# A change to a kernel

A Trainium2 kernel in raw Bass. Each change is traced through the code before it is run; then its result is given, and at the end why.

## The inputs

From the reference program:

~~~python
D_MODEL = 1024
BATCH = 1
SEQ = 256
DEPTH = 2
N_MIXERS = 2
N_HEADS = 16
HEAD_DIM = D_MODEL // N_HEADS
BLOCK_Q = 128
POOL_WINDOWS = (2, 4, 8, 16)
N_POOL_GROUPS = len(POOL_WINDOWS)
POOL_GROUP = D_MODEL // N_POOL_GROUPS
D_FF = 2816
PLE_DIM = 256
EPS = 1e-6
N_MIXERS_2 = 3
HEAD_DIM_2 = 64
N_HEADS_2 = D_MODEL // HEAD_DIM_2
D_FF_2 = 4 * D_MODEL
ROPE_THETA = 10000.0
NORM_EPS = 1e-6
NEG_INF = -1e30
NSA_KV_GROUPS = 4
NSA_CMP_LEN = 32
NSA_CMP_STRIDE = 16
NSA_CMP_HIDDEN = 4 * HEAD_DIM_2
NSA_SEL_LEN = 64
NSA_TOP_N = 16
NSA_WINDOW = 512
NSA_SEL_QBLOCK = 32
NSA_FORCE_BONUS = 1000.0
FOX_QBLOCK = 128
SWA_KV_HEADS = 2
SWA_WINDOW = 128
BAND_QBLOCK = 128
N_LAYERS_A = len(range(0, DEPTH, N_MIXERS_2))
N_LAYERS_B = len(range(1, DEPTH, N_MIXERS_2))
N_LAYERS_C = len(range(2, DEPTH, N_MIXERS_2))
_drawn_inputs = setup_inputs
def setup_inputs(seed=0):
    out = dict(first_inputs(seed))
    for name, value in second_inputs(seed + 1).items():
        if name != "x":
            out[name + "_2"] = value
    return out
def setup_inputs(seed=0):
    import zlib
    import numpy as np
    out = dict(_drawn_inputs(seed))
    spreads = {}
    factors = {'q_norm': 4.208, 'k_norm': 4.619, 'norm_ple': 5.321}
    for name, (base, spread) in spreads.items():
        noise = np.random.default_rng([zlib.crc32(name.encode()), seed]).standard_normal(out[name].shape)
        drawn = base * np.exp(spread * noise) if base else spread * noise
        out[name] = jnp.asarray(drawn.astype(out[name].dtype))
    for name, factor in factors.items():
        out[name] = (out[name] * factor).astype(out[name].dtype)
    return out
~~~

## The kernel

This version passes the check below. Parts that the changes do not touch are left out, as marked.

~~~python
from contextlib import ExitStack
import numpy as np
import concourse.bass as bass
from concourse import mybir
P = 128
TOKENS, DM = 256, 1024
TT = TOKENS // P
KC = DM // P
HEADS, DH = 16, 64
PAIRS = HEADS // 2
SLOT_HEAD = (0, 2, 1, 3)
PAIRED_HALVES = [(0, False), (2, True), (3, True), (1, False), (2, False), (0, True), (3, False), (1, True)]
GROUPS = 4
HG = HEADS // GROUPS
# ... lines 15 to 45 left out
for _name, _n in [("ident", P), ("after_neg", P), ("ones_neg", 1), ("ones", 1),
                  ("mask", 2 * P), ("cmp_mask", TT * CPAD),
                  ("cmp_valid", TT), ("head_block", HG), ("pick", HEADS)]:
# ... lines 49 to 67 left out
GATES = 5888
# ... lines 69 to 73 left out
NSA_ROUND = [("slc", 0), ("win", 0), ("cmp", None), ("slc", 1), ("win", 1)]
NSA_JOBS = 4 * len(NSA_ROUND)
def nsa_job(n):
    i, thread = divmod(n, 2)
    br, pair = NSA_ROUND[i % len(NSA_ROUND)]
    return thread, 2 * (i // len(NSA_ROUND)) + thread, br, pair
POST = ("nsa", "fox", "mlp")
class Signal:
    def __init__(self, nc, ctx, name, free=0):
        self.sem = ctx.enter_context(nc.semaphore(name))
        self.free = free
        self.seen = {}
    def due(self, who, step=1, turn=None):
        v = self.seen.get(who, 0 if who == "pe" else self.free) + step
        self.seen[who] = v
        if turn is not None:
            v = v + turn.i * turn.each[self]
        return self.sem, v
# ... lines 92 to 94 left out
def network_kernel(nc, stream, x_in, consts_in, cols_in, p_in, count_in, table_in, out):
    f32, f32r = mybir.dt.float32, mybir.dt.float32r
    ALU, ACT, AX = mybir.AluOpType, mybir.ActivationFunctionType, mybir.AxisListType
# ... lines 98 to 106 left out
    with ctx:
# ... lines 108 to 118 left out
        X = sb("X", KC * TOKENS)
# ... lines 120 to 132 left out
        ps = ctx.enter_context(nc.psum_tensor("ps", [P, 8 * 512], f32))
        def bank(b, a=0, n=512):
            return ps[:, b * 512 + a:b * 512 + a + n]
# ... lines 136 to 154 left out
        def exps(n):
            o = NSA_EXP + n % 2 * 768
            return at(o, 512), at(o + 512, 256)
# ... lines 158 to 160 left out
        def two_banks(b):
            return ps[:, b * 512:(b + 2) * 512].rearrange("p (r x) -> p r x", r=2)
        def cmp_turned(thread):
            return at(NSA_WIN + thread * 256, 256)
# ... lines 165 to 176 left out
        def xs(c, n=1):
            return X[:, c * TOKENS:(c + n) * TOKENS]
# ... lines 179 to 205 left out
        nmax, rsum, coefs = stat[:, 80:96], stat[:, 96:112], stat[:, 112:128]
        cq = stat[:, 128:160]
        def S(name, free=0):
            return Signal(nc, ctx, name, free)
        cols_in_done, const_in, x_in_done = S("cols_in_done"), S("const_in"), [S(f"x_in_done{i}") for i in range(4)]
        piece_in, piece_hi, piece_lo = [S(f"piece_in{k}") for k in range(KC + 4)], S("piece_hi"), S("piece_lo")
        row_in, out_done = S("row_in"), S("out_done")
        raw_in = [S(f"raw_in{r}") for r in range(RAW)]
        hi_done, lo_done, unit_used = S("hi_done"), S("lo_done"), S("unit_used")
        x_ready, normed, squares_ready = S("x_ready"), S("normed"), S("squares_ready")
        copied_act, copied_dve, turned = S("copied_act"), S("copied_dve"), S("turned")
        post_rstd, rows_copied = S("post_rstd"), S("rows_copied")
        squares_added, sums_full = S("squares_added"), S("sums_full")
        var_ready, rstd_ready, rstd_full, rstd_read = S("var_ready"), S("rstd_ready"), S("rstd_full"), S("rstd_read")
        hT_full, hT_hi_done, hT_ready = S("hT_full"), S("hT_hi_done"), S("hT_ready")
        gu_full, scaled, silu_done, second_scaled = S("gu_full"), S("scaled"), S("silu_done"), S("second_scaled")
        rows_ready, rows_turned = S("rows_ready"), S("rows_turned")
        hid_ready, hid_hi_done, hid_split = S("hid_ready"), S("hid_hi_done"), S("hid_split")
        acc_full = S("acc_full")
        proj_full, proj_free = S("proj_full"), [S("proj_free0", 3), S("proj_free1", 3)]
        p_hi_done, p_ready, sg_ready = S("p_hi_done"), S("p_ready"), S("sg_ready")
        u_hi_done, pool_full, pooled = S("u_hi_done"), S("pool_full"), S("pooled")
        sq_ready, ssq_ready, rstdq_ready, qn_ready = S("sq_ready"), S("ssq_ready"), S("rstdq_ready"), S("qn_ready")
        qk_full, tr_act, tr_dve = S("qk_full"), S("tr_act"), S("tr_dve")
# ... lines 230 to 235 stand in the diff
        cos_done, rot_full, rope_done, dup_full, dup_act, taken, nsa_v = (
            S("cos_done"), S("rot_full"), S("rope_done"), S("dup_full"), S("dup_act"), S("taken"), S("nsa_v"))
        gate_exp, gates_turned, hid_exp, masks_ready = S("gate_exp"), S("gates_turned"), S("hid_exp"), S("masks_ready")
        gatesT_ready, hidT_full, hidcV_ready, hid_cmp = S("gatesT_ready"), S("hidT_full"), S("hidcV_ready"), S("hid_cmp")
        gates_ready, win_tmp, win_hi, win_ready = S("gates_ready"), S("win_tmp"), S("win_hi"), S("win_ready")
        hidc_ready, cmp_full, cmp_kv = S("hidc_ready"), S("cmp_full"), S("cmp_kv")
        c_taken, forget_hi, forget_split = S("c_taken"), S("forget_hi"), S("forget_split")
        fl_soft, c_full, c_ready = S("fl_soft"), S("c_full"), S("c_ready")
        qk_taken, v_taken = S("qk_taken"), S("v_taken")
        aside_done = S("aside_done")
        act_step, dve_step, pool_step, odd_done = S("act_step"), S("dve_step"), S("pool_step"), S("odd_done")
        split = {"act": 0, "dve": 0}
        blocks_done = {"pe": 0, "act": 0, "dve": 0}
        def all_of(who, sigs, n):
            for s in sigs:
# ... lines 251 to 280 left out
        def _(pe):
# ... lines 282 to 376 left out
            def spread(b):
                pe.wait_ge(*rstd_ready.due(me))
                for tok in range(TT):
                    mm = nc.tensor.matmul(bank(b, TOKENS + tok * P, P), rstd[:, tok:tok + 1].broadcast_to((P, P)), ident, start=True, stop=True, skip_group_check=True)
                mm.then_inc(rstd_full.sem, 1)
            def sums(s):
# ... lines 383 to 388 left out
                for tok in range(TT):
                    mm = nc.tensor.matmul(bank(7, tok * P, P), at(SQUARES + tok * P, P), K("ones").broadcast_to((P, P)), start=tok == 0, stop=True, skip_group_check=True)
# ... lines 391 to 505 left out
            def A(b0, h, a, n):
                return ps[:, b0 * 512 + h * 256 + a:b0 * 512 + h * 256 + a + n]
            def stick(s, u0):
# ... lines 509 to 515 left out
                def scores(g):
# ... lines 517 to 520 left out
                    for s, later in PAIRED_HALVES:
                        h = HG * g + SLOT_HEAD[s]
# ... lines 523 to 528 left out
                        else:
                            nc.tensor.matmul(A(3, s, 0, 256), head(KT, h, 0, P), head(QT, h), start=True, stop=True)
                    mm.then_inc(z_full.sem, 1)
                def after(g):
# ... lines 533 to 536 left out
                    for b in range(2):
                        nc.tensor.matmul(bank(b), K("after_neg"), nA[:, b * 512:(b + 1) * 512], start=True, stop=False, skip_group_check=True)
                        for s in (2 * b, 2 * b + 1):
                            nc.tensor.matmul(A(0, s, P, P), K("ones_neg").broadcast_to((P, P)), nB[:, s * P:(s + 1) * P], start=False, stop=True, skip_group_check=True)
# ... lines 541 to 545 left out
                def weighted(g):
# ... lines 547 to 550 left out
                    for pair in range(HG // 2):
                        for tile in range(TT):
                            for j in (2 * pair, 2 * pair + 1):
                                h, s = HG * g + j, SLOT_HEAD[j]
                                r, o = DH * (h % 2), STICK_HEADS[g] * 512 + pair * TOKENS
# ... lines 556 to 615 left out
            def fox(s, u0):
# ... lines 617 to 654 left out
                def scores(g):
# ... lines 656 to 658 left out
                    for s in range(HG):
                        h = HG * g + SLOT_HEAD[s]
                        pick = PICK[:, h:h + 1].broadcast_to((P, P))
                        nc.tensor.matmul(A(0, s, 0, 256), pick, FORGET, start=s % 2 == 0, stop=False, skip_group_check=True)
                        nc.tensor.matmul(bank(2, s * P, P), pick, FORGET[:, 0:P], start=s == 0, stop=False, skip_group_check=True)
                    for s, first in PAIRED_HALVES:
                        h = HG * g + SLOT_HEAD[s]
# ... lines 666 to 671 left out
                        else:
                            nc.tensor.matmul(A(0, s, 0, 256), head(QT, h, P, P), head(KT, h, 0, 256), start=False, stop=True, skip_group_check=True)
                    mm.then_inc(s_full.sem, 1)
                def transposed(g):
                    pe.wait_ge(*pB_ready.due(me))
                    pe.wait_ge(*pA_ready.due(me))
                    for s in range(HG):
                        sA, sB = at(s * 256, 256), at(1024 + s * P, P)
                        nc.tensor.transpose(A(0, s, 0, P), sB, ident)
                        nc.tensor.transpose(A(0, s, P, P), sA[:, 0:P], ident)
                        mm = nc.tensor.transpose(bank(2, s * P, P), sA[:, P:256], ident)
                    mm.then_inc(t_full.sem, 1)
                def weighted(g):
# ... lines 685 to 692 left out
                    for pair in range(HG // 2):
                        for tile in range(TT):
                            for j in (2 * pair, 2 * pair + 1):
                                h, s = HG * g + j, SLOT_HEAD[j]
                                r, o = DH * (h % 2), 3 * 512 + pair * TOKENS
                                v = at(QKV + 4096 + tile * DM + h * DH, DH)
                                if tile == 0:
                                    nc.tensor.matmul(ps[r:r + DH, o:o + TOKENS], v, tA[:, s * 256:(s + 1) * 256], start=pair == 0, stop=False, skip_group_check=True)
# ... lines 701 to 741 left out
            def nsa(s, u0):
# ... lines 743 to 805 left out
                def scores(n):
                    thread, g, br, pair = nsa_job(n)
# ... lines 808 to 819 left out
                    for r in range(2):
                        nc.tensor.matmul(bank(a + r, 0, 256), q_of(h + r, P), k_of(br, h + r, 256), start=True, stop=False, skip_group_check=True)
                    for r in range(2):
                        nc.tensor.matmul(bank(a + r, 256, P), q_of(h + r, 0), k_of(br, h + r, P), start=False, stop=False, skip_group_check=True)
                    mask = MASK_M.unsqueeze(1).broadcast_to((P, 2, P))
# ... lines 825 to 827 left out
                def transposed(n):
                    thread, g, br, pair = nsa_job(n)
                    a = 2 * thread
                    eA, eB = exps(n)
                    pe.wait_ge(*pA_ready.due(me))
                    if br == "cmp":
                        for qt in range(TT):
                            mm = nc.tensor.transpose(bank(a, 256 + qt * P, P), eA[:, qt * P:(qt + 1) * P], ident)
                    else:
                        pe.wait_ge(*pB_ready.due(me))
                        for r in range(2):
                            nc.tensor.transpose(bank(a, r * 256, P), eB[:, r * P:(r + 1) * P], ident)
                            nc.tensor.transpose(bank(a, r * 256 + P, P), eA[:, r * 256:r * 256 + P], ident)
                            mm = nc.tensor.transpose(bank(a + 1, r * P, P), eA[:, r * 256 + P:(r + 1) * 256], ident)
                    mm.then_inc(t_full.sem, 1)
                def weighted(n, then=None):
                    thread, g, br, pair = nsa_job(n)
                    step = 2 * (n // 10) + pair
# ... lines 846 to 849 left out
                    pe.wait_ge(nsa_v.sem, 1 if br == "slc" else 2)
                    if step:
                        pe.wait_ge(hT_ready.sem, heads_before + step)
# ... lines 853 to 855 left out
                    o = 7 * 512 + thread * TOKENS
                    for r in range(2):
                        h = HG * g + 2 * pair + r
                        rows = slice(DH * r, DH * r + DH)
                        nc.tensor.matmul(ps[rows, o:o + TOKENS], v_of(br, h, 0), tA[:, r * 256:(r + 1) * 256], start=br == "slc" and thread == 0, stop=False, skip_group_check=True)
                        nc.tensor.matmul(ps[rows, o + P:o + TOKENS], v_of(br, h, 1), tB[:, r * P:(r + 1) * P], start=False, stop=False, skip_group_check=True)
                def weighted_cmp(first, pair):
                    for thread in range(2):
                        g = first + thread
                        mm = nc.tensor.matmul(bank(7, thread * TOKENS, TOKENS), CMP_V[:, g * 256 + pair * P:g * 256 + (pair + 1) * P], cmp_turned(thread),
# ... lines 866 to 927 left out
                pe.wait_ge(gates_ready.sem, 1)
# ... lines 929 to 1018 left out
        def _(act):
# ... lines 1020 to 1031 left out
            def step(ins):
                ins.then_inc(act_step.sem, 1)
                act.wait_ge(*act_step.due(me))
# ... lines 1035 to 1058 left out
            def norm_rows(end, ahead, kind):
                split_to(end + ahead)
                for b in (0, 2, 1, 3):
# ... lines 1062 to 1065 left out
                    nc.scalar.activation(at(SQUARES + b * 512, 512), out_of(kind, b), ACT.Square, accum_out=row_squares[:, b:b + 1]).then_inc(squares_ready.sem, 1)
# ... lines 1067 to 1134 left out
            def stick(s, u0):
# ... lines 1136 to 1147 left out
                def logs(n):
# ... lines 1149 to 1153 left out
                    step(nc.scalar.activation(b, LOGW[n][1], ACT.Abs))
                    nc.scalar.activation(a, a, ACT.Exp, scale=-1.0)
                    step(nc.scalar.activation(b, b, ACT.Exp, scale=-1.0))
                    nc.scalar.activation(a, a, ACT.Ln, bias=1.0)
                    nc.scalar.activation(b, b, ACT.Ln, bias=1.0).then_inc(l_ready.sem, 1)
                def weights(n):
                    act.wait_ge(*warg_ready.due(me))
                    nc.scalar.activation(LOGW[n][0], LOGW[n][0], ACT.Exp)
                    nc.scalar.activation(LOGW[n][1], LOGW[n][1], ACT.Exp).then_inc(w_raw.sem, 1)
# ... lines 1163 to 1185 left out
                weights(0)
# ... lines 1187 to 1189 left out
                weights(1)
# ... lines 1191 to 1197 left out
                weights(2)
                transposed_high(1, STICK_HEADS[1])
                split_to(u0 + 15)
                weights(3)
# ... lines 1202 to 1206 left out
            def fox(s, u0):
# ... lines 1208 to 1210 left out
                step(nc.scalar.activation(LOG1P, LOGF, ACT.Abs))
                step(nc.scalar.activation(LOG1P, LOG1P, ACT.Exp, scale=-1.0))
                nc.scalar.activation(LOG1P, LOG1P, ACT.Ln, bias=1.0).then_inc(l_ready.sem, 1)
# ... lines 1214 to 1221 left out
                def exponentials():
                    act.wait_ge(*max_ready.due(me))
                    for s in range(HG):
                        for qt in range(TT):
                            e = at(s * 256, 256) if qt else at(1024 + s * P, P)
                            c, to = qt * HG + s, qt * HG + SLOT_HEAD[s]
                            ins = nc.scalar.activation(e, e, ACT.Exp, bias=nmax[:, c:c + 1], accum_out=rsum[:, to:to + 1])
                    ins.then_inc(p_done.sem, 1)
# ... lines 1230 to 1243 left out
                exponentials()
# ... lines 1245 to 1250 left out
                exponentials()
# ... lines 1252 to 1256 left out
                exponentials()
# ... lines 1258 to 1263 left out
                exponentials()
# ... lines 1265 to 1267 left out
            def nsa(s, u0):
                def copy_duplicates(kv):
                    for b in range(2):
                        act.wait_ge(*dup_full.due(me))
                        src = bank(4 + b).rearrange("p (g t) -> p g t", g=2)
                        dst = at(NSA_DUP + kv * 1024 + b * 512, 512).rearrange("p (g t) -> p g t", g=2)
                        nc.scalar.activation(dst[0:DH], src[0:DH], ACT.Copy)
                        nc.scalar.activation(dst[DH:P, :, 0:TOKENS - 1], src[DH:P, :, 1:TOKENS], ACT.Copy).then_inc(dup_act.sem, 1)
                def windows_high(kv):
                    if kv:
                        act.wait_ge(unit_used.sem, u0 + 9)
                    else:
                        act.wait_ge(*win_tmp.due(me))
                    nc.scalar.activation(hid_hi[:, 0:NWIN * 16], at(NSA_WIN + kv * 16 * NWIN, NWIN * 16), ACT.Copy).then_inc(win_hi.sem, 1)
                def values(branch, used, b):
                    act.wait_ge(unit_used.sem, used)
# ... lines 1284 to 1303 stand in the diff
                    if br == "cmp":
                        nc.scalar.activation(cmp_turned(thread), bank(2 * thread, 256, 256), ACT.Copy).then_inc(tA_done.sem, 1)
                    else:
                        nc.scalar.activation(turned_of(n)[0], bank(2 * thread), ACT.Copy).then_inc(tA_done.sem, 1)
                def heads_high(q):
                    act.wait_ge(*hT_full.due(me))
                    if q == 0:
                        act.wait_ge(unit_used.sem, u0 + 15)
                    nc.scalar.activation(pair_of_chunks(hT_hi, q), bank(7).rearrange("p (a t) -> p a t", a=2), ACT.Copy).then_inc(hT_hi_done.sem, 1)
                def hidden_exp(kv):
                    act.wait_ge(unit_used.sem, u0 + 9 + 3 * kv)
                    nc.scalar.activation(HIDC[0:NWIN, kv * CMP_HID:(kv + 1) * CMP_HID], bank(5, 0, CMP_HID)[0:NWIN], ACT.Exp, scale=-1.0).then_inc(hid_exp.sem, 1)
                def hidden_keys():
                    act.wait_ge(*zeros_ready.due(me, 2))
                    act.wait_ge(*hidT_full.due(me))
                    for fc in range(2):
# ... lines 1320 to 1324 left out
                nc.scalar.preload_act_table(ACT.Exp)
# ... lines 1326 to 1328 left out
                nc.scalar.activation(GATES_T[0:48], GATES_T[0:48], ACT.Exp, scale=-1.0).then_inc(gate_exp.sem, 1)
# ... lines 1330 to 1334 left out
                exponentials(0)
                exponentials(1)
# ... lines 1337 to 1340 left out
                exponentials(2)
# ... lines 1342 to 1348 left out
                exponentials(3)
# ... lines 1350 to 1355 left out
                exponentials(4)
                exponentials(5)
                copy_turned(4)
                copy_turned(5)
                exponentials(6)
                heads_high(0)
                exponentials(7)
# ... lines 1363 to 1365 left out
                exponentials(8)
                copy_turned(8)
                exponentials(9)
                copy_turned(9)
                exponentials(10)
                heads_high(1)
                copy_turned(10)
                exponentials(11)
                copy_turned(11)
                exponentials(12)
                copy_turned(12)
                exponentials(13)
                copy_turned(13)
                exponentials(14)
                copy_turned(14)
                exponentials(15)
                copy_turned(15)
                exponentials(16)
                heads_high(2)
                copy_turned(16)
                exponentials(17)
                copy_turned(17)
                exponentials(18)
                exponentials(19)
# ... lines 1390 to 1439 left out
        def _(dve):
# ... lines 1441 to 1450 left out
            def step(ins):
                ins.then_inc(dve_step.sem, 1)
                dve.wait_ge(*dve_step.due(me))
            def piece_low(k):
# ... lines 1455 to 1459 left out
                ins = nc.vector.tensor_tensor(unit_cols(w_lo, r, a * 512, 512), raw[:, r * UNIT + a * 512:r * UNIT + (a + 1) * 512],
# ... lines 1461 to 1466 left out
            def low(s, first, n=2):
                for c in range(first, first + n):
                    dve.wait_ge(*hT_hi_done.due(me))
                    nc.vector.scalar_tensor_tensor(chunk(hT_of(s)[1], c), xs(c), C("gains", s * KC + c, 1), f(chunk(hT_of(s)[0], c)), ALU.mult, ALU.subtract).then_inc(hT_ready.sem, 1)
            def add_squares(given):
                total = at(SQUARES, 512)
                for b in range(1, 4):
                    dve.wait_ge(squares_ready.sem, given + b + 1)
                    step(nc.vector.tensor_tensor(total, total, at(SQUARES + b * 512, 512), ALU.add))
                nc.vector.tensor_tensor(at(SQUARES, TOKENS), at(SQUARES, TOKENS), at(SQUARES + TOKENS, TOKENS), ALU.add).then_inc(squares_added.sem, 1)
            def mean_square(b):
                dve.wait_ge(*sums_full.due(me))
                nc.vector.tensor_scalar(var, ps[:, b * 512:b * 512 + TT * P:P], 1.0 / DM, EPS, ALU.mult, ALU.add).then_inc(var_ready.sem, 1)
# ... lines 1480 to 1483 left out
            def by_token(n):
                return R.unsqueeze(1).broadcast_to((P, n, TOKENS))
            def chunked(ap):
                return ap.rearrange("p (c t) -> p c t", t=TOKENS)
            def times_rstd(dst, src, scale=None):
                if scale is None:
                    return nc.vector.tensor_tensor(chunked(dst), chunked(src), by_token(2), ALU.mult)
                return nc.vector.scalar_tensor_tensor(chunked(dst), chunked(src), scale, by_token(2), ALU.mult, ALU.mult)
            def ffn(s, u0):
                def one(j, u, t=None):
# ... lines 1494 to 1498 left out
                    for tok in range(TT):
                        dve.wait_ge(*silu_done.due(me, turn=t))
                        ins = nc.vector.scalar_tensor_tensor(at(ACT_AT + tok * 256, 256), bank(b0 + tok, 256, 256), rstd[:, tok:tok + 1],
                                                             sil[:, tok * 256:(tok + 1) * 256], ALU.mult, ALU.mult)
# ... lines 1503 to 1528 left out
            def mlp(s, u0):
                second = at(ACT_AT + 512, 512)
                def one(j, ahead, t=None):
# ... lines 1532 to 1536 left out
                    nc.vector.tensor_tensor(at(ACT_AT, 512), second, second, ALU.mult).then_inc(hid_ready.sem, 1)
# ... lines 1538 to 1560 left out
            def add_to_x(s, kind, end, post):
                more = s + 1 < len(stages)
                if kind in POST:
                    split_to(end + (2 if kind == "nsa" else 3))
                    given = 4 * (s + 1 + post)
                    for tok in range(TT):
                        dve.wait_ge(squares_ready.sem, given + 2 * tok + 1)
                        nc.vector.tensor_copy(rows_of_out(tok), out_bank(tok))
                        step(nc.vector.tensor_scalar(half_var[:, tok:tok + 1], row_squares[:, tok:tok + 1], 1.0 / DM, EPS, ALU.mult, ALU.add))
                        dve.wait_ge(squares_ready.sem, given + 2 * tok + 2)
                        nc.vector.scalar_tensor_tensor(var[:, tok:tok + 1], row_squares[:, tok + 2:tok + 3], 1.0 / DM, half_var[:, tok:tok + 1],
                                                       ALU.mult, ALU.add).then_inc(var_ready.sem, 1)
# ... lines 1573 to 1577 left out
                    nc.vector.tensor_scalar(ROOTS[1], ident, rstd[:, 1:2], None, ALU.mult).then_inc(copied_dve.sem, 1)
                    def add(c):
                        if c % 2 == 0:
                            dve.wait_ge(*turned.due(me))
                        nc.vector.scalar_tensor_tensor(xs(c), turned_bank(c), C("post_gains", post * KC + c, 1), xs(c),
                                                       ALU.mult, ALU.add).then_inc(x_ready.sem, 1)
# ... lines 1584 to 1591 left out
                for b in range(4):
# ... lines 1593 to 1597 left out
                    if kind == "ple":
                        dve.wait_ge(*sg_ready.due(me))
                        step(nc.vector.tensor_tensor(at(b * 512, 512), at(b * 512, 512), acc, ALU.mult))
                        ins = nc.vector.tensor_tensor(xb, xb, at(b * 512, 512), ALU.add)
                    elif kind == "ffn":
                        ins = nc.vector.scalar_tensor_tensor(xb, acc, 0.5, xb, ALU.mult, ALU.add)
                    elif kind == "stick":
                        ins = nc.vector.tensor_tensor(xb, acc, xb, ALU.add)
                    else:
                        for c in (2 * b, 2 * b + 1):
                            ins = nc.vector.scalar_tensor_tensor(xs(c), bank(4 + b, (c % 2) * TOKENS, TOKENS), C("pool_scale", c, 1), xs(c), ALU.mult, ALU.add)
# ... lines 1609 to 1613 left out
            def evacuate(dst, done, parts=1, own=None):
# ... lines 1615 to 1619 left out
                nc.vector.tensor_scalar(dst, src, rstd[:, 1:2], None, ALU.mult).then_inc(proj_free[1].sem, 1)
# ... lines 1621 to 1630 left out
            def stick(s, u0):
                def keys(i, b):
                    for half in range(2):
                        dve.wait_ge(*qk_full.due(me))
                        nc.vector.tensor_scalar(at(i * DM + KT + half * 512, 512), bank(b + half), C("k_gain"), None, ALU.mult).then_inc(tr_dve.sem, 1)
                def head_sums():
                    dve.wait_ge(*sq_ready.due(me))
                    nc.vector.tensor_reduce(ssq, at(ACT_AT, DM).rearrange("p (a d) -> p a d", d=DH), AX.X, ALU.add).then_inc(ssq_ready.sem, 1)
                def normed_heads(off):
                    rows = at(off, DM).rearrange("p (a d) -> p a d", d=DH)
                    dve.wait_ge(*rstdq_ready.due(me))
                    nc.vector.tensor_tensor(rows, rows, rstdq.unsqueeze(2).broadcast_to((P, HEADS, DH)), ALU.mult).then_inc(qn_ready.sem, 1)
                def stay(n):
                    dve.wait_ge(*l_ready.due(me))
                    for nst, z, l in zip(NST[n % 2], LOGW[n], LOGS):
                        ins = nc.vector.scalar_tensor_tensor(nst, z, 0.0, l, ALU.max, ALU.add)
                    ins.then_inc(nst_raw.sem, 1)
                def log_sigmoid(n):
                    dve.wait_ge(*nst_raw.due(me))
                    for z, l in zip(LOGW[n], LOGS):
                        ins = nc.vector.scalar_tensor_tensor(z, z, 0.0, l, ALU.min, ALU.subtract)
# ... lines 1652 to 1700 left out
            def A(b0, h, a, n):
                return ps[:, b0 * 512 + h * 256 + a:b0 * 512 + h * 256 + a + n]
            def slots(ap):
                return ap.rearrange("p (pair odd) -> p odd pair", odd=2).unsqueeze(3)
            def fox(s, u0):
# ... lines 1706 to 1709 left out
                def masked_scores(g):
                    dve.wait_ge(*s_full.due(me))
                    for s in range(HG):
                        h = HG * g + SLOT_HEAD[s]
                        nc.vector.scalar_tensor_tensor(at(s * 256, 256), A(0, s, 0, 256), cq[:, HEADS + h:HEADS + h + 1], K("mask"), ALU.add, ALU.add)
                        ins = nc.vector.scalar_tensor_tensor(at(1024 + s * P, P), bank(2, s * P, P), cq[:, h:h + 1], K("mask", P, P), ALU.add, ALU.add)
                    step(ins)
                    nc.vector.tensor_reduce(nmax[:, 0:HG], at(1024, 512).rearrange("p (h k) -> p h k", h=HG), AX.X, ALU.max, negate=True)
                    nc.vector.tensor_reduce(nmax[:, HG:2 * HG], at(0, 1024).rearrange("p (h k) -> p h k", h=HG), AX.X, ALU.max, negate=True).then_inc(max_ready.sem, 1)
                def weights():
                    dve.wait_ge(*p_done.due(me))
                    nc.vector.reciprocal(coefs[:, 0:TT * HG], rsum[:, 0:TT * HG]).then_inc(coef_ready.sem, 1)
                    dve.wait_ge(*coef_ready.due(me))
                    A = at(0, 1024).rearrange("p (o a k) -> p o a k", o=2, a=2)
                    nc.vector.tensor_tensor(A, A, slots(coefs[:, HG:2 * HG]).broadcast_to((P, 2, 2, 2 * P)), ALU.mult).then_inc(pA_ready.sem, 1)
# ... lines 1725 to 1734 left out
                step(nc.vector.tensor_tensor(LOGF, bank(0, 0, TOKENS), R, ALU.mult))
# ... lines 1736 to 1738 left out
                step(nc.vector.scalar_tensor_tensor(LOGF, LOGF, 0.0, LOG1P, ALU.min, ALU.subtract))
                nc.vector.tensor_tensor_scan(MINUS_C, K("ones").broadcast_to((P, TOKENS)), LOGF, 0.0, ALU.mult, ALU.subtract).then_inc(c_ready.sem, 1)
# ... lines 1741 to 1746 left out
                nc.vector.tensor_scalar(cq, bank(3, 0, 2 * HEADS), -1.0, None, ALU.mult).then_inc(c_taken.sem, 1)
# ... lines 1748 to 1752 left out
                weights()
# ... lines 1754 to 1760 left out
                weights()
# ... lines 1762 to 1767 left out
                weights()
# ... lines 1769 to 1775 left out
                weights()
                copy_transposed()
                heads_low(3)
            def nsa(s, u0):
                gates = at(GATES, 96).rearrange("p (t h x) -> p t h x", t=TT, x=3)
                cmp_rows = TT * HG
# ... lines 1782 to 1784 left out
                def rope(n, b, dst):
# ... lines 1786 to 1789 left out
                    step(nc.vector.tensor_tensor(x, bank(b).rearrange("p (c t) -> p c t", c=2),
                                                 table("sin").unsqueeze(1).broadcast_to((P, 2, TOKENS)), ALU.mult))
                    nc.vector.tensor_tensor(dst, dst, q, ALU.add).then_inc(rope_done.sem, 1)
                def windows(kv):
                    dve.wait_ge(*dup_act.due(me, 2))
                    hf = CMP_LEN // 2
                    pos = C("cmp_pos", kv * hf, hf).unsqueeze(2).unsqueeze(3).broadcast_to((P, hf, GROUPS, NCMP))
# ... lines 1797 to 1802 left out
                    dve.wait_ge(*win_hi.due(me))
                    nc.vector.tensor_tensor(hid_lo[:, 0:NWIN * 16], at(NSA_WIN + kv * NWIN * 16, NWIN * 16), f(hid_hi[:, 0:NWIN * 16]), ALU.subtract).then_inc(win_ready.sem, 1)
                def maxima(n):
                    thread, g, br, pair = nsa_job(n)
                    a, c = 2 * thread, 4 * thread
                    dve.wait_ge(*s_full.due(me))
                    if br == "cmp":
                        S = exps(n)[0][:, 0:256]
                        m3 = K("cmp_mask").rearrange("p (t c) -> p t c", t=TT)
                        for qt in range(TT):
                            ins = nc.vector.tensor_tensor(S[:, qt * P:(qt + 1) * P].rearrange("p (r j c) -> p r j c", r=2, j=2),
                                                          two_banks(a)[:, :, qt * 2 * CPAD:(qt + 1) * 2 * CPAD].rearrange("p r (j c) -> p r j c", j=2),
                                                          m3[:, qt:qt + 1, :].unsqueeze(1).broadcast_to((P, 2, 2, CPAD)), ALU.add)
                            if qt == TT - 1:
                                step(ins)
                        m, rows = nmax[:, 8:16], S.rearrange("p (a d) -> p a d", a=cmp_rows)
                        step(nc.vector.tensor_reduce(m, rows, AX.X, ALU.max, negate=True))
                        nc.vector.tensor_tensor(rows, rows, m.unsqueeze(2).broadcast_to((P, cmp_rows, CPAD)), ALU.add).then_inc(max_ready.sem, 1)
# ... lines 1821 to 1832 stand in the diff
                        total, coef = rsum[:, 8:16], coefs[:, 8:16]
                        c3 = coef.rearrange("p (t h) -> p t h", t=TT)
                        step(nc.vector.tensor_reduce(total, rows, AX.X, ALU.add))
                        step(nc.vector.reciprocal(coef, total))
                        step(nc.vector.tensor_tensor(coef.rearrange("p (t r j) -> p t r j", t=TT, r=2), coef.rearrange("p (t r j) -> p t r j", t=TT, r=2),
                                                     gates[:, :, HG * g:HG * (g + 1), 0].rearrange("p t (j r) -> p t r j", r=2), ALU.mult))
# ... lines 1839 to 1852 stand in the diff
                def heads_low(q):
                    dve.wait_ge(*hT_hi_done.due(me))
                    nc.vector.tensor_tensor(pair_of_chunks(hT_lo, q), bank(7).rearrange("p (a t) -> p a t", a=2), f(pair_of_chunks(hT_hi, q)), ALU.subtract).then_inc(hT_ready.sem, 1)
                def gates_down():
                    dve.wait_ge(*gate_exp.due(me))
                    step(nc.vector.tensor_scalar(GATES_T[0:48], GATES_T[0:48], 1.0, None, ALU.add))
                    nc.vector.reciprocal(GATES_T[0:48], GATES_T[0:48]).then_inc(gatesT_ready.sem, 1)
                def hidden(kv):
                    dve.wait_ge(*hid_exp.due(me))
                    e = HIDC[0:NWIN, kv * CMP_HID:(kv + 1) * CMP_HID]
                    step(nc.vector.tensor_scalar(e, e, 1.0, None, ALU.add))
                    step(nc.vector.reciprocal(e, e))
                    nc.vector.tensor_tensor(e, e, bank(5, 0, CMP_HID)[0:NWIN], ALU.mult).then_inc(hidc_ready.sem, 1)
                def hidden_values():
                    dve.wait_ge(*hid_cmp.due(me))
                    dve.wait_ge(*zeros_ready.due(me, 2))
                    for fc in range(2):
                        dst = HIDV[:, fc * 512:(fc + 1) * 512].rearrange("p (g r c) -> p g r c", g=GROUPS, r=HG)
                        ins = nc.vector.tensor_copy(dst[:, :, :, 0:NCMP], bank(5, 128 + fc * 64, NWIN).rearrange("p (g c) -> p g c", g=GROUPS).unsqueeze(2).broadcast_to((P, GROUPS, HG, NCMP)))
                    ins.then_inc(hidcV_ready.sem, 1)
                def compressed():
# ... lines 1874 to 1876 left out
                    for r in range(2):
                        for j in range(2):
                            ins = nc.vector.tensor_scalar(CMP_V.rearrange("p (s t j r d) -> p s t j r d", s=2, t=2, j=2, r=2)[:, :, :, j, r],
                                                          by_group[:, :, r].unsqueeze(2).broadcast_to((P, 2, 2, DH)), K("head_block", 2 * r + j, 1), None, ALU.mult)
# ... lines 1881 to 1896 left out
                nc.vector.tensor_tensor(GATES_T[0:48], bank(6, 0, TOKENS)[0:48], R[0:48], ALU.mult).then_inc(scaled.sem, 1)
# ... lines 1898 to 1902 left out
                nc.vector.tensor_copy(at(GATES, 96), bank(6, 256, 96)).then_inc(gates_ready.sem, 1)
# ... lines 1904 to 1907 left out
                weights(0)
                low_windows(0)
                split_to(u0 + 9)
                weights(1)
# ... lines 1912 to 1918 left out
                weights(2)
# ... lines 1920 to 1923 left out
                weights(3)
# ... lines 1925 to 1939 left out
                weights(4)
                weights(5)
                rope(6, 4, at(QT + 1024, 512))
                t_full.due(me, 2)
                maxima(6)
                split_to(u0 + 17)
                dve.wait_ge(rope_done.sem, 5)
                take(u0 + 15, 6, QS[0], QSCALE)
                weights(6)
                heads_low(0)
                maxima(7)
                rope(7, 6, at(QT + 1536, 512))
                split_to(u0 + 18)
                copy_turned(6)
                split_to(u0 + 19)
# ... lines 1955 to 1977 stand in the diff
                maxima(15)
# ... lines 1979 to 1995 stand in the diff
            def pool(s, u0):
                mean_square(7)
                proj_full.due(me, 2)
                dve.wait_ge(rstd_ready.sem, norm_of[s] + 1)
                for b in range(2):
                    b0 = 2 * (blocks_done[me] % 3)
                    blocks_done[me] += 1
                    for tok in range(TT):
                        dve.wait_ge(*u_hi_done.due(me))
                        nc.vector.scalar_tensor_tensor(pool_u(hid_lo, hT_lo, b, tok, 0, 512), bank(b0 + tok), rstd[:, tok:tok + 1],
                                                       f(pool_u(hid_hi, hT_hi, b, tok, 0, 512)), ALU.mult, ALU.subtract).then_inc(proj_free[tok].sem, 1)
                    if b == 0:
                        split_to(u0 + 8)
                def pooled_low(g):
                    dve.wait_ge(*hT_hi_done.due(me))
# ... lines 2011 to 2013 left out
                for b in range(4):
# ... lines 2015 to 2018 left out
                    inv = at(7168 + b * TOKENS, TOKENS).unsqueeze(1).broadcast_to((P, 2, TOKENS))
                    nc.vector.tensor_tensor(at(2048 + b * 512, 512).rearrange("p (c t) -> p c t", c=2),
                                            bank(b).rearrange("p (c t) -> p c t", c=2), inv, ALU.mult).then_inc(pooled.sem, 1)
# ... lines 2022 to 2057 left out
        def _(pool):
            me = "pool"
            def step(ins):
                ins.then_inc(pool_step.sem, 1)
                pool.wait_ge(*pool_step.due(me))
            def inverse_rms(sums, tmp, dst, n, width):
                step(nc.gpsimd.tensor_scalar(tmp, sums, 1.0 / width, EPS, ALU.mult, ALU.add))
# ... lines 2065 to 2068 left out
            def add_squares():
                total = at(SQUARES, 512)
                pool.wait_ge(*squares_ready.due(me))
                for b in range(1, 4):
                    pool.wait_ge(*squares_ready.due(me))
                    step(nc.gpsimd.tensor_tensor(total, total, at(SQUARES + b * 512, 512), ALU.add))
# ... lines 2075 to 2078 left out
            def diagonal_zero(a, b):
                causal_zero(a.rearrange("p (h q) -> p h q", h=HG)[:, :, 0:P], HG)
                return causal_zero(b.rearrange("p (h q) -> p h q", h=HG), HG)
            def nsa():
                pool.dma_start(at(TABLE, NTABLE), table_in).then_inc(row_in.sem, 16)
                pool.wait_ge(row_in.sem, 64)
                def times_cos(n, done, dst):
                    pool.wait_ge(taken.sem, done)
                    nc.gpsimd.tensor_tensor(dst.rearrange("p (c t) -> p c t", c=2), QS[(n - 1) % 2].rearrange("p (c t) -> p c t", c=2),
                                            table("cos").unsqueeze(1).broadcast_to((P, 2, TOKENS)), ALU.mult).then_inc(cos_done.sem, 1)
                def first_tile_weights(n):
                    thread, g, br, pair = nsa_job(n)
                    if br == "cmp":
                        return
                    pool.wait_ge(*coef_ready.due(me))
                    B = exps(n)[1].rearrange("p (h k) -> p h k", h=2)
                    nc.gpsimd.tensor_tensor(B, B, coefs[:, 4 * thread:4 * thread + 2].unsqueeze(2).broadcast_to((P, 2, P)), ALU.mult).then_inc(pB_ready.sem, 1)
# ... lines 2096 to 2109 left out
            def fox_first_tile_weights():
                for _ in range(GROUPS):
                    pool.wait_ge(*coef_ready.due(me))
                    E = at(1024, 512).rearrange("p (o a k) -> p o a k", o=2, a=2)
                    c = coefs[:, 0:HG].rearrange("p (pair odd) -> p odd pair", odd=2)
                    nc.gpsimd.tensor_tensor(E, E, c.unsqueeze(3).broadcast_to((P, 2, 2, P)), ALU.mult).then_inc(pB_ready.sem, 1)
# ... lines 2116 to 2192 left out
def constants():
# ... lines 2194 to 2207 left out
    put("head_block", i[:, None] // CPAD == np.arange(HG)[None, :])
# ... lines 2209 to 2239 left out
def kernel(**inputs):
# ... lines 2241 to 2255 left out
    q = q.reshape(DM, 2, 2, HG, DH).transpose(0, 1, 3, 2, 4).reshape(DM, DM)
    qs = [q[:, 256 * i:256 * (i + 1)] for i in range(4)]
    head = np.array([4 * (2 * s + r) + 2 * j + t for s in range(2) for t in range(2) for j in range(2) for r in range(2)])
    gates = w[:, 2560:].reshape(DM, HEADS, 3)[:, head].reshape(DM, 3 * HEADS)
    gates = np.concatenate([gates, np.zeros((DM, P - 3 * HEADS), np.float32)], axis=1)
    w1 = v["nsa_cmp_w1_2"][0]
    for part in (kc, vc, ks, qs[0], gates, kw, vs, w1[0], vw, w1[1], qs[1], qs[2], qs[3]):
# ... lines 2263 to 2273 left out
    arrays = {
        "weights": np.stack(units),
# ... lines 2276 to 2279 left out
        "counts": np.ascontiguousarray(np.broadcast_to(counts.reshape(1, -1), (P, 4 * TOKENS))),
# ... lines 2281 to 2288 left out
~~~

## The check

Each version is built for the chip and then run in the instruction-level simulator with its race detector on. The run must end, and the outputs must be finite and agree with the reference within bounds. A version can fail by a data race, a semaphore race, a deadlock, NaN or inf, wrong values, a read of memory that it has not written, or a refusal by the build. The simulator fills memory that was never written with NaN and refuses most reads of bytes that still belong to an earlier tile.

## Change 1, to the kernel above

~~~diff
--- before.py
+++ after.py
@@ -230,6 +230,7 @@
         z_full, z_used, l_ready, l_used, nst_raw, nst_ready = S("z_full"), S("z_used"), S("l_ready"), S("l_used"), S("nst_raw"), S("nst_ready")
         after_full, warg_ready, w_raw, w_ready = S("after_full"), S("warg_ready"), S("w_raw"), S("w_ready")
         s_full, s_used, max_ready, p_done = S("s_full"), S("s_used"), S("max_ready"), S("p_done")
+        first_p = S("first_p")
         t_full, tA_done, tB_done = S("t_full"), S("tA_done"), S("tB_done")
         coef_ready, pA_ready, pB_ready = S("coef_ready"), S("pA_ready"), S("pB_ready")
         zeros_ready = S("zeros_ready")
@@ -1284,20 +1285,28 @@
                     for tok in range(TT):
                         ins = nc.scalar.activation(at(NSA_KV + branch * 512 + tok * 256, 256), bank(b, tok * 256, 256), ACT.Copy, scale=rstd[:, tok:tok + 1])
                     ins.then_inc(nsa_v.sem, 1)
-                def exponentials(n):
+                def exponentials_first(n):
                     thread, g, br, pair = nsa_job(n)
                     act.wait_ge(*max_ready.due(me))
-                    eA, eB = exps(n)
+                    a, c, eB = 2 * thread, 4 * thread, exps(n)[1]
+                    for r in range(2):
+                        ins = nc.scalar.activation(eB[:, r * P:(r + 1) * P], bank(a + r, 256, P), ACT.Exp, bias=nmax[:, c + r:c + r + 1], accum_out=rsum[:, c + r:c + r + 1])
+                    ins.then_inc(first_p.sem, 1)
+                def exponentials_second(n):
+                    thread, g, br, pair = nsa_job(n)
+                    a, c, eA = 2 * thread, 4 * thread, exps(n)[0]
                     if br == "cmp":
+                        act.wait_ge(*max_ready.due(me))
                         nc.scalar.activation(eA[:, 0:256], eA[:, 0:256], ACT.Exp).then_inc(p_done.sem, 1)
                         return
-                    a, c = 2 * thread, 4 * thread
-                    for r in range(2):
-                        nc.scalar.activation(eB[:, r * P:(r + 1) * P], bank(a + r, 256, P), ACT.Exp, bias=nmax[:, c + r:c + r + 1], accum_out=rsum[:, c + r:c + r + 1])
                     for r in range(2):
                         ins = nc.scalar.activation(eA[:, r * 256:(r + 1) * 256], bank(a + r, 0, 256), ACT.Exp, bias=nmax[:, c + 2 + r:c + 3 + r],
                                                    accum_out=rsum[:, c + 2 + r:c + 3 + r])
                     ins.then_inc(p_done.sem, 1)
+                def exponentials(n):
+                    if nsa_job(n)[2] != "cmp":
+                        exponentials_first(n)
+                    exponentials_second(n)
                 def copy_turned(n):
                     thread, g, br, pair = nsa_job(n)
                     act.wait_ge(*t_full.due(me))
@@ -1821,12 +1830,21 @@
                         return
                     nc.vector.tensor_reduce(nmax[:, c:c + 2], two_banks(a)[:, :, 256:384], AX.X, ALU.max, negate=True)
                     nc.vector.tensor_reduce(nmax[:, c + 2:c + 4], two_banks(a)[:, :, 0:256], AX.X, ALU.max, negate=True).then_inc(max_ready.sem, 1)
-                def weights(n):
+                def coefs_of(n, tok):
+                    thread, g, br, pair = nsa_job(n)
+                    h, c = HG * g + 2 * pair, 4 * thread + 2 * tok
+                    step(nc.vector.reciprocal(coefs[:, c:c + 2], rsum[:, c:c + 2]))
+                    return nc.vector.tensor_tensor(coefs[:, c:c + 2], coefs[:, c:c + 2], gates[:, tok, h:h + 2, 1 if br == "slc" else 2], ALU.mult)
+                def weights_first(n):
+                    dve.wait_ge(*first_p.due(me))
+                    if n == 0:
+                        dve.wait_ge(gates_ready.sem, 1)
+                    coefs_of(n, 0).then_inc(coef_ready.sem, 1)
+                    coef_ready.due(me)
+                def weights_second(n):
                     thread, g, br, pair = nsa_job(n)
                     c = 4 * thread
                     dve.wait_ge(*p_done.due(me))
-                    if n == 0:
-                        dve.wait_ge(gates_ready.sem, 1)
                     eA, eB = exps(n)
                     if br == "cmp":
                         rows = eA[:, 0:256].rearrange("p (a d) -> p a d", a=cmp_rows)
@@ -1839,14 +1857,13 @@
                         step(nc.vector.tensor_tensor(c3, c3, K("cmp_valid").unsqueeze(2).broadcast_to((P, TT, HG)), ALU.mult))
                         nc.vector.tensor_tensor(rows, rows, coef.unsqueeze(2).broadcast_to((P, cmp_rows, CPAD)), ALU.mult).then_inc(pA_ready.sem, 1)
                         return
-                    coef = coefs[:, c:c + 4]
-                    c3 = coef.rearrange("p (t h) -> p t h", t=TT)
-                    h = HG * g + 2 * pair
-                    step(nc.vector.reciprocal(coef, rsum[:, c:c + 4]))
-                    nc.vector.tensor_tensor(c3, c3, gates[:, :, h:h + 2, 1 if br == "slc" else 2], ALU.mult).then_inc(coef_ready.sem, 1)
-                    dve.wait_ge(*coef_ready.due(me))
+                    step(coefs_of(n, 1))
                     A = eA.rearrange("p (h k) -> p h k", h=2)
-                    nc.vector.tensor_tensor(A, A, coef[:, 2:4].unsqueeze(2).broadcast_to((P, 2, 2 * P)), ALU.mult).then_inc(pA_ready.sem, 1)
+                    nc.vector.tensor_tensor(A, A, coefs[:, c + 2:c + 4].unsqueeze(2).broadcast_to((P, 2, 2 * P)), ALU.mult).then_inc(pA_ready.sem, 1)
+                def weights(n):
+                    if nsa_job(n)[2] != "cmp":
+                        weights_first(n)
+                    weights_second(n)
                 def copy_turned(n):
                     dve.wait_ge(*t_full.due(me))
                     nc.vector.tensor_copy(turned_of(n)[1], bank(2 * nsa_job(n)[0] + 1, 0, 256)).then_inc(tB_done.sem, 1)
@@ -1955,23 +1972,29 @@
                 weights(7)
                 maxima(8)
                 copy_turned(7)
-                weights(8)
+                weights_first(8)
+                weights_second(8)
                 maxima(9)
                 copy_turned(8)
-                weights(9)
+                weights_first(9)
+                weights_second(9)
                 maxima(10)
                 copy_turned(9)
-                weights(10)
+                weights_first(10)
+                weights_second(10)
                 heads_low(1)
                 maxima(11)
                 copy_turned(10)
-                weights(11)
+                weights_first(11)
+                weights_second(11)
                 maxima(12)
                 copy_turned(11)
-                weights(12)
+                weights_first(12)
+                weights_second(12)
                 maxima(13)
                 copy_turned(12)
-                weights(13)
+                weights_first(13)
+                weights_second(13)
                 maxima(14)
                 copy_turned(13)
                 weights(14)
@@ -1979,17 +2002,21 @@
                 weights(15)
                 t_full.due(me, 2)
                 maxima(16)
-                weights(16)
+                weights_first(16)
+                weights_second(16)
                 heads_low(2)
                 maxima(17)
                 copy_turned(16)
-                weights(17)
+                weights_first(17)
+                weights_second(17)
                 maxima(18)
                 copy_turned(17)
-                weights(18)
+                weights_first(18)
+                weights_second(18)
                 maxima(19)
                 copy_turned(18)
-                weights(19)
+                weights_first(19)
+                weights_second(19)
                 copy_turned(19)
                 heads_low(3)
                 split_to(u0 + 21)
~~~

### Trace

1. Hunks in order.
   - 230: adds one semaphore, `first_p`.
   - 1284: the ACT `exponentials` is split. The first half writes eB and rsum[c:c+2] from columns 256:384 of banks a and a+1, then increments `first_p`. The second half writes eA and rsum[c+2:c+4], then increments `p_done`. A wrapper calls both.
   - 1821: the DVE gains `coefs_of` and `weights_first`.
   - 1839: `weights_second` does the second tile's coefficients and scales A. The wait on `coef_ready` becomes a bare `due`.
   - 1955 and 1979: the DVE calls for 8 to 13 and 16 to 19 are written as first then second, with nothing between.

2. Which jobs are cmp? `NSA_ROUND[i % 5]` is cmp at i = 2 and 7, so n = 4, 5, 14, 15. The unconditional `weights_first` calls cover 8 to 13 and 16 to 19, none of them cmp. Jobs 14 and 15 still go through `weights(n)`, whose wrapper skips the first half. Sixteen `first_p` increments from ACT therefore face sixteen DVE waits.

3. `first_p` values. ACT runs 0, 1, 2, 3, then 4 and 5 without it, then 6, 7 and so on. The DVE runs the same order. Job 0 waits for 1, job 3 for 4, job 6 for 5, job 8 for 7, job 13 for 12, job 16 for 13, job 19 for 16. Only ACT increments it, on engine instructions of a strict FIFO queue, so no foreign increment can meet a wait. The DVE's count starts at 0, because `S("first_p")` has free=0.

4. `max_ready` on ACT. The old code took one `due` per job. The new code takes it in `exponentials_first` for a plain job and in the cmp branch of `exponentials_second` for a cmp job. That is one per job on either path, so later values do not shift. The second half of a plain job reads nmax[c+2:c+4] with no wait of its own. The reduce that writes those bytes is the one carrying `.then_inc(max_ready.sem, 1)`, and the first half on the same queue already waited for it.

5. Does the DVE read rsum too early? `weights_first` reads rsum[c:c+2] after `first_p`, which sits on the r = 1 activation. The r = 0 activation precedes it on ACT, a strict FIFO engine. The kernel already treats two consecutive activations under one increment this way. Meanwhile ACT may be writing rsum[c+2:c+4]. For job 8 (thread 0) that is columns 2:4 against 0:2, and for job 9 it is 6:8 against 4:6. The bytes are disjoint. The second pair is read only after `dve.wait_ge(*p_done.due(me))`.

6. A same-engine read after write on the DVE is not safe by issue order: the Trainium skill's VectorE page says a semaphore is needed.
   - Reciprocal to multiply: `step(nc.vector.reciprocal(...))` waits on `dve_step`.
   - Second pair to A: `step(coefs_of(n, 1))` waits before A reads coefs[c+2:c+4].
   - First pair: its multiply increments `coef_ready` with no DVE wait, but no DVE instruction reads coefs[c:c+2] afterwards within this job. The next instruction touches c+2:c+4.
   The dropped wait protected only the old four-wide use.

7. Could the unwaited multiply on coefs[c:c+2] collide with the reciprocal of job n+2 on the same thread? Between them stand several `step` waits on later DVE instructions, starting with the reciprocal in `coefs_of(n, 1)`. The queue is FIFO, so those waits cover the earlier write.

8. Pool. `first_tile_weights` waits on `coef_ready`, then reads coefs[:, 4*thread:4*thread+2] and rewrites B. Now it can run while ACT is still in the second half. B is 256 columns at o+512 and eA is 512 at o, so ACT's writes do not meet it. B itself was finished before `first_p`, which the DVE observed before it raised `coef_ready`, so the chain from ACT to Pool holds. Pool takes one `due` per plain job, matching one increment each.

9. Does DVE job n+2 overwrite coefs[c:c+2] while Pool reads it for job n? `weights_first(n+2)` follows `first_p`, hence `max_ready(n+2)`, hence `s_full(n+2)`. PE's `transposed(n)` waits on `pB_ready`, which Pool raises after its read. The call order in PE is left out. However, the old four-wide write sat behind this same `s_full` edge, and the split removes no wait from that chain: `p_done(n+2)` contributed only ACT work on the same job.

10. nmax, rsum and eA reuse. `maxima(n+1)` still follows `weights_second(n)`, which waited for `p_done(n)`. `maxima(10)` writes nmax[0:4] after `p_done(8)` and `p_done(9)`, so the ACT bias reads are over. `exponentials_first(10)` needs `max_ready(10)`, which sits behind the rsum reads of job 8, each closed by a `step`.

11. PSUM. Between `first_p` and `p_done` ACT reads banks a and a+1. The DVE in that span touches only coefs, rsum and gates, all in SBUF, and Pool touches eB. PE's transposes into bank a wait on `pA_ready`, which the DVE raises after `p_done`. A bank conflict finds no second party.

12. The gates wait. It moved from `weights(0)` after `p_done` into `weights_first(0)`, ahead of the first read of `gates`. `weights(0)` goes through the wrapper and n = 0 is slc, so it executes. The DVE issued `nc.vector.tensor_copy(at(GATES, 96), ...)` with the increment earlier, so it cannot block for ever.

13. `coef_ready` bookkeeping. `coef_ready.due(me)` stays in `weights_first`, so the DVE's seen count advances once per increment and the `coef_ready` waits in the fox stage keep their values.

14. Shapes and legality. `gates[:, tok, h:h + 2, x]` is [P, 2] against coefs [P, 2]. Integer indices ahead of a kept dimension already appear in `[:, :, :, j, r]`. The largest h is 4*3+2 = 14, so 14:16 fits 16 heads. The branch indices 1 and 2 fit x = 3. All operands are SBUF fp32 on VectorE.

15. Deadlock. ACT waits for nothing between `first_p` and `p_done`, so the DVE's two waits are satisfied in succession. Pool starts no later than before. The one extra semaphore goes against the 256 on the core, of which some are reserved. The printed list stays under that, though the exact total is left open here.

16. Weighing. Every count balances and every moved read has a wait. The riskiest new access is Pool scaling eB while ACT still writes eA. It is closed by `dve.wait_ge(*first_p.due(me))` ahead of the `coef_ready` increment, and by the disjoint halves in `exps`. What remains is the omitted code, which the diff leaves alone. The forecast is that the version passes.

Verdict before the run: it passes the check (chance of passing: 94 in 100).

### Result

The version passed the check. It also gave the right result on a Trainium2 chip.

## Why change 1 passed

A near version failed with a data race:

~~~text
PsumBankConflict: PSUM bank conflict (core 0): Activation READ(ps) and the earlier DVE READ(ps) both use PSUM bank 0, partitions 0-31, and nothing orders them: the earlier instruction is DVE instruction #530 and engine Activation is only synchronized with DVE instructions through #529.
Prior Instruction I-10371 : DVE TensorReduce out=[dt.float32@stat_set+82:[[160, 128], [1, 2]]] in=[dt.float32@ps_set:[[4096, 128], [512, 2], [1, 256]]] op=AluOpType.max axis=AxisListType.X negate=True  update:S[max_ready]++1
[cut]
~~~

From that version to this one:

~~~diff
--- before.py
+++ after.py
@@ -231,5 +231,5 @@
         after_full, warg_ready, w_raw, w_ready = S("after_full"), S("warg_ready"), S("w_raw"), S("w_ready")
         s_full, s_used, max_ready, p_done = S("s_full"), S("s_used"), S("max_ready"), S("p_done")
-        first_max, first_p = S("first_max"), S("first_p")
+        first_p = S("first_p")
         t_full, tA_done, tB_done = S("t_full"), S("tA_done"), S("tB_done")
         coef_ready, pA_ready, pB_ready = S("coef_ready"), S("pA_ready"), S("pB_ready")
@@ -1288,5 +1288,5 @@
                 def exponentials_first(n):
                     thread, g, br, pair = nsa_job(n)
-                    act.wait_ge(*first_max.due(me))
+                    act.wait_ge(*max_ready.due(me))
                     a, c, eB = 2 * thread, 4 * thread, exps(n)[1]
                     for r in range(2):
@@ -1295,7 +1295,7 @@
                 def exponentials_second(n):
                     thread, g, br, pair = nsa_job(n)
-                    act.wait_ge(*max_ready.due(me))
                     a, c, eA = 2 * thread, 4 * thread, exps(n)[0]
                     if br == "cmp":
+                        act.wait_ge(*max_ready.due(me))
                         nc.scalar.activation(eA[:, 0:256], eA[:, 0:256], ACT.Exp).then_inc(p_done.sem, 1)
                         return
@@ -1829,5 +1829,5 @@
                         nc.vector.tensor_tensor(rows, rows, m.unsqueeze(2).broadcast_to((P, cmp_rows, CPAD)), ALU.add).then_inc(max_ready.sem, 1)
                         return
-                    nc.vector.tensor_reduce(nmax[:, c:c + 2], two_banks(a)[:, :, 256:384], AX.X, ALU.max, negate=True).then_inc(first_max.sem, 1)
+                    nc.vector.tensor_reduce(nmax[:, c:c + 2], two_banks(a)[:, :, 256:384], AX.X, ALU.max, negate=True)
                     nc.vector.tensor_reduce(nmax[:, c + 2:c + 4], two_banks(a)[:, :, 0:256], AX.X, ALU.max, negate=True).then_inc(max_ready.sem, 1)
                 def coefs_of(n, tok):
~~~

The riskiest pair is an ACT exponential reading banks a and a+1 while the DVE still reduces them. `maxima` first reduces `two_banks(a)[:, :, 256:384]`, then `two_banks(a)[:, :, 0:256]`. The columns differ, but the banks are the same. Only the second reduce carries `.then_inc(max_ready.sem, 1)`, and `exponentials_first` begins with `act.wait_ge(*max_ready.due(me))`. ACT therefore touches the banks after both reduces.

The near version put `first_max` on the first reduce and let `exponentials_first` wait on that. The message names DVE #530, which writes `stat_set+82`. That is `nmax[:, 2:4]`, so c = 0. It reads 256 columns in each of two banks and increments `max_ready`: the second reduce of a thread 0 job. Activation was synchronized only through #529, likely the first reduce. The ACT read is likely `bank(a + r, 256, P)` with r = 0, in bank 0.

The deciding rule is in the message and in the Trainium skill's PSUM page: two engines may not access one bank and quadrant together, reads against reads and disjoint columns included. The near version on a chip: not run. By that page it could raise `PSUM_COLLISION` and return wrong data. The kernel before the change kept one `max_ready` wait ahead of all exponentials.

The trace in hindsight. Step 4 holds the deciding fact, that the second reduce carries the increment ACT awaits, but uses it only for nmax and never for the banks. Step 11 is false where it says the DVE "in that span touches only coefs, rsum and gates, all in SBUF": before `weights_first(8)` comes `copy_turned(7)`, which reads bank 2*1+1 = 3 and may still run after ACT raised `first_p`. It is harmless, since job 8 uses banks 0 and 1. Step 10 is too broad where it says `maxima(n+1)` follows `weights_second(n)`: no maxima call stands between `weights(0)` and `weights(1)` or between `weights(4)` and `weights(5)`, so `maxima(1)` and `maxima(5)` come before `weights(0)` and `weights(4)`, in left-out lines. That is harmless to nmax, since `maxima(1)` writes nmax[4:8] while job 0 uses 0:4, and the exponential of a cmp job takes no bias from nmax. Step 16 ranks Pool's eB scaling as riskiest; the near run shows the bank pair was closer. Step 9 leans on PE's left-out order. The pass settles the semaphore total and supports step 9's ordering in the checker.

To carry over. When a wait is split so that one engine starts on part of a PSUM tile earlier, compare banks and quadrants rather than columns, and check that the increment sits on the other engine's last access to those banks, reads included, or on a later compute instruction of that engine.
